# A change to a kernel

A Trainium2 kernel in raw Bass. Each change is traced through the code before it is run; then its result is given, and at the end why.

## The inputs

From the reference program:

~~~python
D_MODEL = 1024
BATCH = 1
SEQ = 1024
DEPTH = 2
N_A = max(1, DEPTH // 2)
N_B = DEPTH - N_A
D_CONV = D_MODEL
CONV_K = 3
N_HEADS = 16
HEAD_DIM = D_MODEL // N_HEADS
D_ATTN = N_HEADS * HEAD_DIM
Q_BLOCK = 128
EPS = 1e-6
DEPTH_2 = 1
CHUNK = 64
POOL_WINDOWS = (2, 4, 8, 16)
N_POOL_GROUPS = len(POOL_WINDOWS)
POOL_GROUP_DIM = D_MODEL // 8
POOL_DIM = N_POOL_GROUPS * POOL_GROUP_DIM
N_HEADS_2 = 8
HEAD_DIM_2 = D_MODEL // 16
V_HEAD_DIM = 2 * HEAD_DIM_2
QK_DIM = N_HEADS_2 * 2 * HEAD_DIM_2
V_DIM = N_HEADS_2 * V_HEAD_DIM
IN_DIM = POOL_DIM + 2 * QK_DIM + V_DIM
D_FF = 4 * D_MODEL
N_BRANCHES = 2
_drawn_inputs = setup_inputs
def setup_inputs(seed=0):
    out = dict(first_inputs(seed))
    for name, value in second_inputs(seed + 1).items():
        if name != "x":
            out[name + "_2"] = value
    return out
def setup_inputs(seed=0):
    import zlib
    import numpy as np
    out = dict(_drawn_inputs(seed))
    spreads = {}
    factors = {'a_mod_b': 3.24,
     'a_norm_g': 3.092,
     'kv_mod_b': 8.0,
     'kv_norm_g': 8.0,
     'b_mod_b': 7.354,
     'b_norm_g': 8.0,
     'g_k_2': 3.519,
     'g_sub_2': 2.973,
     'b_gate_2': 8.0,
     'pool_scale_2': 3.918}
    for name, (base, spread) in spreads.items():
        noise = np.random.default_rng([zlib.crc32(name.encode()), seed]).standard_normal(out[name].shape)
        drawn = base * np.exp(spread * noise) if base else spread * noise
        out[name] = __import__('jax').numpy.asarray(drawn.astype(out[name].dtype))
    for name, factor in factors.items():
        out[name] = (out[name] * factor).astype(out[name].dtype)
    return out
~~~

## The kernel

This version passes the check below. Parts that the changes do not touch are left out, as marked.

~~~python
from contextlib import ExitStack
import numpy as np
import concourse.bass as bass
from concourse import mybir
F32 = mybir.dt.float32
F32R = mybir.dt.float32r
ALU = mybir.AluOpType
ACT = mybir.ActivationFunctionType
AX_X = mybir.AxisListType.X
ds = bass.ds
P = 128
D = 1024
S = 1024
KT = D // P
ST = S // P
HALF = 512
# ... lines 17 to 19 left out
HD = 64
BIG = 2.0 ** 100
# ... lines 22 to 57 left out
_USES = (("ain", 16, 16, 0), ("aout", 4, 4, 0), ("kv", 8, 8, 8), ("qz", 0, 65, 64),
         ("bout", 4, 4, 0), ("pool", 2 - C_POOL % 2, 2 - (C_POOL + 1) % 2, 0), ("ga", 3, 2, 0), ("gp", 8, 8, 0),
         ("qkv2", 23 + GA_LATE, 1, 0), ("ab", 4, 4, 0), ("wo", 3 + C_WO % 2, 4 - C_WO % 2, 1), ("ff", 16, 16, 0))
# ... lines 61 to 67 left out
def out_pair(name, base, c):
    if name == "wo":
        return (2, 0) if c == 0 else ((base + c) % 2, (c - 1) // 2)
    return (base + c) % 2, c // 2
FILL = {name: KT * n for n, name in enumerate(("a", "kv", "qz", "y", "mix", "ab", "ffn"))}
# ... lines 73 to 76 left out
        self.eng, self.sem, self.n = eng, sem, 0
# ... lines 78 to 127 left out
def block_kernel(nc, xt, cb, vecs, consts, mods, wst, out):
    with ExitStack() as ctx:
        def sem(name):
            return ctx.enter_context(nc.semaphore(name))
        at = [nc.sbuf_base]
        def place(name, cols, dt=F32, where=at):
            where[0] = (where[0] + 127) // 128 * 128
            t = nc.alloc_sbuf_tensor_at(name, [P, cols], dt, offset=where[0])
            where[0] += cols * 4
            assert where[0] <= nc.sbuf_usable_end, (name, where[0] - nc.sbuf_usable_end)
            return t
        X_AT = at[0]
        X = place("X", KT * S)
        at[0] = (at[0] + 127) // 128 * 128
        HH = place("HH", KT * S, F32R)
        HL_AT = at[0]
        HL = place("HL", KT * S, F32R)
        WR0 = place("WR0", D)
        WR0_AT = at[0] - 4 * D
        WH = [place(f"WH{i}", D, F32R) for i in range(2)]
        WH_AT = [at[0] - 8 * D, at[0] - 4 * D]
        WL = [place(f"WL{i}", D, F32R) for i in range(2)]
        WL_AT = [at[0] - 8 * D, at[0] - 4 * D]
        VEC = place("VEC", NV)
        at[0] = (at[0] + 127) // 128 * 128
        MOD_AT = at[0]
        MOD = place("MOD", N_MODS)
# ... lines 155 to 162 stand in the diff
        EPSQ = place("EPSQ", 1)
        GFE = place("GFE", KT)
        NLAM = place("NLAM", 1)
        GQ8 = place("GQ8", 1)
        GS8 = place("GS8", 1)
        ATT0 = at[0]
        TMP, TMP_AT = [], []
        for i in range(5):
            cols = S + (0 if i in (2, 3) else PADW)
            TMP.append(place(f"TMP{i}", cols))
            TMP_AT.append(at[0] - 4 * cols)
        T = [t[:, 0:S] for t in TMP]
        TP = TMP[4][:, PADW:]
        SCR0 = at[0]
        CB = T[1]
        MRAW = nc.alloc_sbuf_tensor_at("MRAW", [P, 2 * KT * D], F32, offset=(SCR0 + 127) // 128 * 128)
        MR = [T[0], nc.alloc_sbuf_tensor_at("MR1", [P, D], F32, offset=(SCR0 + 127) // 128 * 128 + 4 * S * 7)[:, :]]
        XSQ = nc.alloc_sbuf_tensor_at("XSQ", [P, KT * S], F32, offset=HL_AT)
        WR1 = nc.alloc_sbuf_tensor_at("WR1", [P, D], F32, offset=HL_AT - 4 * S)
        AE = [nc.alloc_sbuf_tensor_at(f"AE{i}", [P, S], F32, offset=(SCR0 + 127) // 128 * 128 + 4 * S * (6 + i)) for i in range(2)]
        WR3 = nc.alloc_sbuf_tensor_at("WR3", [P, D], F32, offset=(SCR0 + 127) // 128 * 128 + 4 * S)
# ... lines 184 to 188 left out
        VS = place("VS", S, F32, r)
        VST = place("VST", S, F32, r)
        r = [SCR0]
        YPH = place("YPH", 4 * S, F32R, r)
        YPL = place("YPL", 4 * S, F32R, r)
        MXH = place("MXH", 4 * S, F32R, r)
        MXL = place("MXL", 4 * S, F32R, r)
        RS2 = nc.alloc_sbuf_tensor_at("RS2", [P, S], F32, offset=SCR0 + 7 * 4 * S)
        r = [ATT0]
        bQH, bQL = ([place(f"b{n}{i}", S, F32R, r) for i in range(2)] for n in ("QH", "QL"))
        bZS = [place(f"bZS{i}", S, F32, r) for i in range(2)]
        bB = [[place(f"bB{i}{h}", S, F32, r) for h in range(2)] for i in range(2)]
        bC = [place(f"bC{i}", S + 8, F32, r) for i in range(2)]
        bN = [place(f"bN{h}", S, F32, r) for h in range(2)]
# ... lines 203 to 208 stand in the diff
        dAT = [nc.alloc_sbuf_tensor_at(f"dAT{i}", [P, 2 * S], F32, offset=XAT + 8 * S * i) for i in range(2)]
        bAT = [[nc.alloc_sbuf_tensor_at(f"bAT{i}{h}", [P, 2 * S], F32, offset=XAT + 8 * S * (2 * i + h)) for h in range(2)]
               for i in range(2)]
        r = [ATT0]
        slots = (ATT0 + 127) // 128 * 128
        STG = {name: [nc.alloc_sbuf_tensor_at(f"STG{name}{i}", [P, S], F32, offset=at + 4 * S * n)
                      for i, n in enumerate(places)]
               for name, at, places in (("y", (B_KV + 127) // 128 * 128, (0, 2, 4, 6)), ("ab", slots, (0, 2, 4, 6)))}
        r = [ATT0]
        ATT = (ATT0 + 127) // 128 * 128
        dQH, dQL, dKH, dKL = ([place(f"d{n}{i}", S, F32R, r) for i in range(2)] for n in ("QH", "QL", "KH", "KL"))
        dV, dVR = ([place(f"d{n}{i}", S, F32, r) for i in range(2)] for n in ("V", "VR"))
        GAS = [nc.alloc_sbuf_tensor_at(f"GAS{i}", [P, S], F32, offset=ATT + (8 + 2 * i) * 4 * S) for i in range(2)]
        raw_at = [[ATT + (2 * n + i) * 4 * S for i in range(2)] for n in (1, 3)]
        dQR, dKR = ([nc.alloc_sbuf_tensor_at(f"d{n}{i}", [P, S], F32, offset=a[i]) for i in range(2)]
                         for n, a in zip(("QR", "KR"), raw_at))
        dSQ, dRS, dP1 = (place("d" + n, S, F32, r) for n in ("SQ", "RS", "P1"))
        dOT = [place(f"dOT{i}", S, F32, r) for i in range(2)]
        dP0 = [place(f"dP0{i}", S, F32, r) for i in range(2)]
        dBIAS = [place(f"dBIAS{i}", S, F32, r) for i in range(2)]
        def at_bytes(name, offset, cols, dt=F32):
            return nc.alloc_sbuf_tensor_at(name, [P, cols], dt, offset=offset)
        U_RAW = [[kt_at(XAT, 4 * i + m) for m in range(2)] for i in range(2)]
        U_RAW = [[at_bytes(f"uRAW{i}{m}", a, D) for m, a in enumerate(pair)] for i, pair in enumerate(U_RAW)]
        u_slots = (TMP_AT[0], kt_at(XAT, 2), kt_at(XAT, 3), WR0_AT, WH_AT[1], WL_AT[1], TMP_AT[2])
# ... lines 234 to 255 left out
        PS = ctx.enter_context(nc.psum_tensor("PS", [P, 8 * HALF], F32))
        PAIR = [PS[:, p * S:(p + 1) * S] for p in range(4)]
# ... lines 258 to 269 left out
        def turned_blocks(n, base=TB):
            return PS[:, base:base + n * P].rearrange("p (k q) -> p k q", q=P)
# ... lines 272 to 286 left out
        def up_bank(i):
            return PS[:, U_BANK[i] * HALF:(U_BANK[i] + 1) * HALF]
# ... lines 289 to 306 left out
        ld_c = sem("ld_c")
# ... lines 308 to 345 left out
        kv_kh = sem("kv_kh")
        kv_read = sem("kv_read")
        kv_raw_hi = sem("kv_raw_hi")
        kv_raw_lo = sem("kv_raw_lo")
        kv_raw_read = sem("kv_raw_read")
        v_first = sem("v_first")
        st_k = sem("st_k")
        st_v = sem("st_v")
        b_ld = sem("b_ld")
        b_sg = sem("b_sg")
        b_qh = sem("b_qh")
        b_s = sem("b_s")
        b_c = sem("b_c")
        b_dn = sem("b_dn")
# ... lines 360 to 365 stand in the diff
        b_av = sem("b_av")
        b_o = sem("b_o")
        b_st = sem("b_st")
        raw_hi = sem("raw_hi")
        raw_lo = sem("raw_lo")
        p_mx = sem("p_mx")
        p_last = sem("p_last")
        p_mh = sem("p_mh")
        p_ml = sem("p_ml")
        p_g = sem("p_g")
        p_yh = sem("p_yh")
        p_yl = sem("p_yl")
        gp_st = sem("gp_st")
        ga_st = sem("ga_st")
# ... lines 380 to 433 left out
        def _(sp):
# ... lines 435 to 445 left out
            sp.dma_start(VEC[:, :], vecs).then_inc(ld_c, 16)
            sp.dma_start(WR0[:, :], wst[0]).then_inc(ld_w, 16)
            sp.dma_start(WR1[:, :], wst[1]).then_inc(ld_w1, 16)
            for g in range(4):
                sp.dma_start(X[:, 2 * g * S:2 * (g + 1) * S], xt[:, 2 * g * S:2 * (g + 1) * S]).then_inc(ld_x[g], 16)
                if g == 0:
                    sp.dma_start(IDF[:, :], consts[:, K_ID:K_ID + P]).then_inc(ld_c, 16)
                    sp.dma_start(TRF[:, :], consts[:, K_TRI:K_TRI + P]).then_inc(ld_c, 16)
# ... lines 454 to 511 left out
            def operand_back(src, name, first=0, last=KT - 2):
                for k in range(first, last):
                    if k >= 4:
                        sp.wait_ge(f_lo, FILL[name] + k - 3)
                    sp.dma_start(STG[name][k % 4][:, :], src[k]).then_inc(back[k % 4], 16)
# ... lines 517 to 577 left out
            operand_back(y_d, "ab", 0, 4)
            for n in range(GA_LATE):
                if n < 2:
                    load_moved(C_AB + n)
                sp.wait_ge(free[0], USED["ab"][0] - GA_LATE + n + 1)
                sp.dma_start(g_a[GA_FIRST + n], GAS[n % 2][:, :]).then_inc(ga_late[n % 2], 16)
            operand_back(y_d, "ab", 4)
# ... lines 585 to 588 left out
            sp.wait_ge(f_lo, FILL["ab"] + KT - 2)
# ... lines 590 to 607 left out
            def load_down(t):
                e, m = t // PASS, t % PASS
                for n in range(2):
                    at = C_FF + e // 2 * 2 * KT + KT + 2 * m + n
                    cols = slice(e % 2 * HALF, (e % 2 + 1) * HALF)
# ... lines 613 to 694 left out
        def _(pe):
            def mm3(dst0, lh, ll, RH, RL, k, start, stop):
                for l, rr, a, z in ((lh, RH, start, False), (lh, RL, False, False), (ll, RH, False, stop)):
                    for q in (0, HALF):
                        last = pe.matmul(PS[:, dst0 + q:dst0 + q + HALF], l, rr[:, k * S + q:k * S + q + HALF],
                                         start=a, stop=z)
                return last
            def step(c, slot, pair, RH, RL, k, nk=KT, read=None):
# ... lines 703 to 705 left out
                b = slice(k * P, (k + 1) * P)
# ... lines 707 to 717 left out
            def two_chunks(c, slots, pairs, used, operand, RH=HH, RL=HL, between=None):
                pe.wait_ge(free[pairs[0]], used[0])
                for k in range(KT):
                    pe.wait_ge(operand[0], operand[1] + (k + 1))
                    step(c, slots[0], pairs[0], RH, RL, k)
                    if k == 1:
                        pe.wait_ge(free[pairs[1]], used[1])
                    if 1 <= k <= 5:
                        step(c + 1, slots[1], pairs[1], RH, RL, k - 1)
                for k in range(5, KT):
                    if k == KT - 1 and between:
                        between()
                    step(c + 1, slots[1], pairs[1], RH, RL, k)
            def chunks(name, base, n, RH, RL, operand=None, first=0):
                u = USED[name]
                with pe.Fori(first, n // 2) as i:
                    for m in range(2):
                        s = (base + m) % 2
                        chunk(2 * i + (base + m), s, s, i + u[s], RH, RL, operand=operand if m == 0 else None)
            def sum_squares(added, acc, dst=2 * S):
                pe.wait_ge(sq_added, added)
                for h in (0, HALF):
                    last = pe.matmul(PS[:, dst + h:dst + h + HALF], ONES[:, :], acc[:, h:h + HALF], start=True, stop=True)
                last.then_inc(ss, 1)
            pe.wait_ge(s_const, 1)
            for k in range(0, KT, 2):
                pe.wait_ge(sq_pair, k // 2 + 1)
                for h in (0, HALF):
                    last = pe.matmul(PS[:, 2 * S + h:2 * S + h + HALF], ONES[:, :], kt(XSQ, k)[:, h:h + HALF],
# ... lines 747 to 749 left out
            def input_chunks(j, first=False):
                if first:
# ... lines 752 to 755 left out
                    for k in range(KT):
                        pe.wait_ge(a_raw_lo, k + 1)
                        for m in range(2):
                            for half in (WH[m], WL[m]):
                                pe.matmul(PS[:, 3 * S + m * HALF:3 * S + m * HALF + 1], half[:, k * P:(k + 1) * P].bitcast(F32),
# ... lines 761 to 772 left out
            for k in range(KT):
                pe.wait_ge(kv_raw_lo, k + 1)
                if k == KT - 1:
                    for kk in range(KT):
                        for half in (WH[0], WL[0]):
                            pe.matmul(PS[:, 3 * S:3 * S + 1], half[:, kk * P:(kk + 1) * P].bitcast(F32),
# ... lines 779 to 783 left out
            def kv_chunks(i, first=False, final=False):
                def turn_values():
# ... lines 786 to 790 left out
                    for t in range(ST):
                        b = slice(t * P, (t + 1) * P)
                        last = pe.transpose(PS[:, 2 * S + t * P:2 * S + (t + 1) * P], VST[:, b], IDF[:, :])
# ... lines 794 to 809 left out
            def value_sum(t, n, V):
                for i, kb in enumerate((0, t, *range(1, t))):
                    r = 1 if kb == t else 0
                    last = pe.matmul(PS[:, OB + (2 * n + r) * P:OB + (2 * n + 2) * P], V[:, kb * P:(kb + 1) * P],
# ... lines 814 to 821 left out
            def attention_b(j, par, fill=True, first=False):
                def turn(t, h):
                    if t < 0 and first:
                        return
                    pe.wait_ge(b_a, 2 * ST * j + (2 * t + h + 1))
                    for g in range(len(GROUP_BLOCKS[t % ST])):
                        t0, h0, g0 = pair_group_two_back(t, h, g)
                        if not (first and t0 < 0):
                            pe.wait_ge(b_at[h0], NG * j + (group_index(t0) + g0 + 1))
                        base = turn_bank(t, h, g)
                        for n, kb in enumerate(blocks_of(t % ST, g)):
                            last = pe.transpose(PS[:, base + n * P:base + (n + 1) * P],
                                                bB[t % 2][h][:, kb * P:(kb + 1) * P], IDF[:, :])
                        last.then_inc(b_t, 1)
# ... lines 836 to 842 stand in the diff
                        for c0 in range(0, n, HALF):
# ... lines 844 to 855 stand in the diff
                    if not (first and t == 1):
                        pe.wait_ge(b_o, ST // 2 * j + (t - 1) // 2)
                    for h in range(2):
                        pe.wait_ge(b_at[h], NG * j + group_index(t + 1))
                    V, t = bV[par if t >= 0 else 1 - par], t % ST
                    o, end = value_bank(t)
                    for i, kb in enumerate((0, t, *range(1, t))):
                        r = 1 if kb == t else 0
                        for h in range(2):
                            last = pe.matmul(PS[h * HD:(h + 1) * HD, o + r * P:end], value_weights(V, kb, h),
                                             bAT[t // 2 % 2][h][:, (2 * kb + r) * P:(2 * kb + 2) * P],
                                             start=i == 0, stop=i == t)
                    last.then_inc(b_av, 1)
                k = 0
# ... lines 870 to 872 left out
                def steps(n):
                    nonlocal k
                    for _ in range(n):
                        half, i = k // (3 * KT), k % (3 * KT)
                        k += 1
                        ci, c0 = half // 2, half % 2 * HALF
                        c = 2 * j + (C_QZ + 1 + ci)
                        if i == 0:
# ... lines 881 to 884 left out
                            if c0 == 0:
                                weights(c)
                        l, rr = ((WH, HH), (WH, HL), (WL, HH))[i % 3]
                        kb = i // 3
                        last = pe.matmul(PS[:, 0:HALF], l[1 - ci][:, kb * P:(kb + 1) * P],
                                         rr[:, kb * S + c0:kb * S + c0 + HALF], start=i == 0, stop=i == 3 * KT - 1)
                        if i == 3 * KT - 1:
                            last.then_inc(chunk_done if c0 else b_dn, 1)
# ... lines 893 to 950 left out
            def group(g):
                b = slice(g * P, (g + 1) * P)
# ... lines 953 to 974 left out
            def group_sums(n, at=0):
                pe.wait_ge(d_sq, n)
                for h in (0, HALF):
                    last = pe.matmul(PS[:, at + h:at + h + HALF], dBD[:, :], dSQ[:, h:h + HALF], start=True, stop=True)
                last.then_inc(d_ss, 1)
            def turn_values(j, par):
                pe.wait_ge(d_v, j + 1)
                for t in range(ST):
                    b = slice(t * P, (t + 1) * P)
                    last = pe.transpose(PS[:, b], dVR[par][:, b], IDF[:, :])
                last.then_inc(d_vt, 1)
            def output_sums(n, at=OSUM):
                pe.wait_ge(d_sq, n)
                for h, o in enumerate(at):
                    last = pe.matmul(PS[:, o:o + HALF], ONES[:, :], dSQ[:, h * HALF:(h + 1) * HALF], start=True, stop=True)
# ... lines 990 to 1000 left out
            def attention_d(j, par, fill=True, first=False):
                used = 3 * j + (ud[0] + 1)
                def turn(s, g):
# ... lines 1004 to 1008 left out
                    for n, kb in enumerate(blocks_of(s % ST, g)):
                        last = pe.transpose(PS[:, TB + n * P:TB + (n + 1) * P], dP0[s % 2][:, kb * P:(kb + 1) * P], IDF[:, :])
                    last.then_inc(d_t, 1)
                def scores(s):
                    n = (s + 1) * P
                    q = slice(s * P, (s + 1) * P)
# ... lines 1015 to 1022 left out
                    for i, (l, rr) in enumerate(parts):
                        for c0 in range(0, n, HALF):
                            w = min(HALF, n - c0)
                            for m in range(2):
                                rows, base = slice(m * HD, (m + 1) * HD), (1 + m) * S
                                last = pe.matmul(PS[:, base + c0:base + c0 + w], l[par][rows, q], rr[par][rows, c0:c0 + w],
                                                 start=i == 0, stop=i == 2)
                                if i == 2 and c0 + w == n:
# ... lines 1031 to 1080 left out
                pe.wait_ge(free[0], USED["ab"][0])
                for kb in range(KT):
                    if kb == 2:
                        output_sums(3 * KT, OSUM_LAST)
                    pe.wait_ge(f_lo, FILL["ab"] + kb + 1)
# ... lines 1086 to 1095 left out
            u = USED["ab"]
# ... lines 1097 to 1109 left out
            def product(i, kps):
                for kp in kps:
                    w = slice(kp * P, (kp + 1) * P)
# ... lines 1113 to 1116 left out
            def half_squares(h):
                pe.matmul(PS[:, 7 * HALF:8 * HALF], ONES[:, :], T[1][:, h * HALF:(h + 1) * HALF],
# ... lines 1119 to 1155 left out
            def down_product(i, e):
                for kp in range(2):
                    w = slice(kp * P, (kp + 1) * P)
# ... lines 1159 to 1183 left out
        def _(act):
# ... lines 1185 to 1192 left out
            def load_ln():
                act.activation(SM[:, 15:16], EPSC[:, 0:1], ACT.Ln)
            def root(dst, src, tmp):
                links(act.activation(tmp, src, ACT.Ln, bias=EPSC[:, 0:1], scale=1.0 / D))
# ... lines 1197 to 1204 left out
            def operand_hi(name, k, own):
                if k < KT - 2:
                    times = (1 + (k % 4 < 2)) * (name == "ab") + k // 4 + 1
                    act.wait_ge(back[k % 4], 16 * times)
                src = STG[name][k % 4] if k < KT - 2 else own[k % 2]
# ... lines 1210 to 1229 left out
                    root(T[0], PAIR[2], TP)
            def first_input(k):
                if k < KT - 1:
                    act.wait_ge(a_raw_read, k + 1)
                if k == 2:
                    split_w(2, 0)
                if k == 3:
                    act.wait_ge(ld_w, 48)
                    act.wait_ge(chunk_done, 3)
                    act.activation(WH[1][:, :], WR3[:, :], ACT.Identity).then_inc(w_hi, 1)
                    for m in range(2):
                        ins = act.activation(SM[:, 12 + m:13 + m], PS[:, 3 * S + m * HALF:3 * S + m * HALF + 1], ACT.Identity)
                    ins.then_inc(a_shift, 1)
                    act.wait_ge(a_shift, 1)
# ... lines 1244 to 1252 stand in the diff
                    act.activation(T[2], PAIR[0], ACT.Identity).then_inc(free[0], 1)
                    split_w(4 * j + 2, 0)
                    split_w(4 * j + 3, 1)
                split_w(4 * j + 4, 0)
                act.wait_ge(chunk_done, 4 * j + 5)
                if first:
                    act.wait_ge(f_lo, FILL["a"] + KT)
                else:
                    act.wait_ge(free[1], 2 * j + 2)
                act.activation(T[2], PAIR[1], ACT.Sigmoid).then_inc(ain_sg, 1)
                split_w(4 * j + 5, 1)
                act.wait_ge(ain_y, j + 1)
                act.activation(kt(GH, j), T[3], ACT.Identity).then_inc(g_hi, 1)
            input_gates(0, first=True)
            with act.Fori(1, KT) as j:
                input_gates(j)
            def squares_of_new(name, base, operand=None):
                for c in range(KT):
                    s = (base + c) % 2
                    at, n = out_pair(name, base, c)
# ... lines 1273 to 1279 left out
                    split_w(base + c + 2, s)
# ... lines 1281 to 1288 left out
            def first_values(k):
# ... lines 1290 to 1292 left out
                if k == 4:
                    links(act.activation(SM[:, 12:13], PS[:, 3 * S:3 * S + 1], ACT.Identity))
# ... lines 1295 to 1333 left out
            def attention_b(j, par, fill=True, first=False):
# ... lines 1335 to 1344 left out
                def weigh(t, h):
                    n = (t + 1) * P
                    src = PS[:, (1 + h) * S:(1 + h) * S + n]
                    act.wait_ge(b_s, 2 * ST * j + (2 * t + h + 1))
                    if not (first and t == 0):
                        act.wait_ge(b_l[h], ST * j + t)
                    act.activation(bN[h][:, 0:n], src, ACT.Sigmoid, scale=-HD ** -0.5).then_inc(b_c, 1)
                    act.activation(bB[t % 2][h][:, 0:n], src, ACT.Sigmoid, scale=HD ** -0.5).then_inc(free[1 + h], 1)
                def evict(i):
                    cols = slice(i % 2 * HALF, (i % 2 + 1) * HALF)
# ... lines 1355 to 1358 left out
                    if i < 2:
                        if i == 0 and not first:
                            act.wait_ge(b_st, 16 * j)
                        act.activation(bZS[par][:, cols], PS[:, 0:HALF], ACT.Sigmoid).then_inc(b_dh, 1)
                    else:
                        act.activation(bQH[1 - par][:, cols], PS[:, 0:HALF], ACT.Identity).then_inc(b_dh, 1)
# ... lines 1365 to 1414 left out
            for g in range(1, 4):
# ... lines 1416 to 1421 left out
                else:
                    act.wait_ge(ss, 4)
                    links(act.activation(RS2[:, :], PAIR[2], ACT.Ln, bias=EPSC[:, 0:1], scale=1.0 / D))
# ... lines 1425 to 1455 left out
            def ln_d(n):
                act.wait_ge(d_ss, n)
                act.activation(dSQ[:, :], PAIR[0], ACT.Ln, bias=EPSC[:, 0:1], scale=1.0 / HD).then_inc(free[0], 1)
            def ln_outputs(n, at=OSUM):
                act.wait_ge(d_ss, n)
                for h, o in enumerate(at):
                    last = act.activation(dSQ[:, h * HALF:(h + 1) * HALF], PS[:, o:o + HALF], ACT.Ln,
                                          bias=EPSC[:, 0:1], scale=1.0 / P)
# ... lines 1464 to 1476 left out
            for n, (hi, raw) in enumerate(((dQH[0], dQR[0]), (dKH[0], dKR[0]))):
# ... lines 1478 to 1485 left out
                links(act.activation(dSQ[:, :], PAIR[2 + n], ACT.Ln, bias=EPSC[:, 0:1], scale=1.0 / HD))
# ... lines 1487 to 1497 left out
            def attention_d(j, par, fill=True, first=False):
# ... lines 1499 to 1562 left out
                if not fill:
                    stage_gate(2)
                    operand_hi("ab", 0, dOT)
# ... lines 1566 to 1568 left out
                    operand_hi("ab", 1, dOT)
# ... lines 1570 to 1572 left out
                    for k in range(2, 5):
                        operand_hi("ab", k, dOT)
                    ln_outputs(3 * KT, OSUM_LAST)
                    exp_d(3 * KT, d_lo, KT)
                    for k in range(5, KT - 1):
                        operand_hi("ab", k, dOT)
                    act.wait_ge(d_n, 3 * KT)
                    operand_hi("ab", KT - 1, dOT)
# ... lines 1581 to 1696 left out
            act.activation(TP[:, 0:HALF], PS[:, 7 * HALF:8 * HALF], ACT.Ln, bias=EPSC[:, 0:1], scale=1.0 / D).then_inc(ss_half, 1)
# ... lines 1698 to 1701 left out
            act.activation(TP[:, HALF:S], PS[:, 7 * HALF:8 * HALF], ACT.Ln, bias=EPSC[:, 0:1], scale=1.0 / D).then_inc(ss_half, 1)
# ... lines 1703 to 1739 left out
        def _(dve):
            links = Links(dve, dve_link)
            def mul_mul(dst, src, scalar, other):
                return dve.scalar_tensor_tensor(out=dst, in0=src, scalar=scalar, in1=other, op0=ALU.mult, op1=ALU.mult)
            def mul_add(dst, src, scalar, other):
                return dve.scalar_tensor_tensor(out=dst, in0=src, scalar=scalar, in1=other, op0=ALU.mult, op1=ALU.add)
            def low(dst, value, high):
                return dve.tensor_tensor(dst, value, high.bitcast(F32), ALU.subtract)
            def add_square(n, acc, src):
# ... lines 1749 to 1751 left out
                dve.tensor_tensor(acc, acc, src, ALU.add).then_inc(sq_added, 1)
            def fill_lo(name, n_rs, scale, shift=None, before=None):
                for k in range(KT + 1):
# ... lines 1755 to 1762 left out
                    if k:
# ... lines 1764 to 1768 left out
                        else:
                            lo = dve.scalar_tensor_tensor(out=kt(HL, k - 1), in0=tmp, scalar=col(MOD, shift + k - 1),
                                                          in1=hi, op0=ALU.add, op1=ALU.subtract)
                        lo.then_inc(f_lo, 1)
            def operand_lo(name, k, own):
                dve.wait_ge(f_hi, FILL[name] + k + 1)
                src = STG[name][k % 4] if k < KT - 2 else own[k % 2]
                low(kt(HL, k), src[:, :], kt(HH, k)).then_inc(f_lo, 1)
            def coefficients(a, g, c, done=False):
                ins = dve.scalar_tensor_tensor(out=COEF[:, c:c + KT], in0=MOD[:, a:a + KT], scalar=1.0,
                                               in1=VEC[:, _V[g]:_V[g] + KT], op0=ALU.add, op1=ALU.mult)
# ... lines 1780 to 1782 left out
            dve.memset(EPSC[:, :], EPS).then_inc(free[0], 1)
# ... lines 1784 to 1791 left out
            dve.tensor_tensor(CB, CB, TP, ALU.mult).then_inc(s_sc, 1)
            dve.wait_ge(s_sc, 1)
            def modulation(dst, weights):
                dve.tensor_tensor_reduce(out=weights, in0=weights, in1=CB, scale=1.0, scalar=0.0, op0=ALU.mult, op1=ALU.add,
                                         accum_out=dst).then_inc(mod_done, 1)
            def add_bias(lo, hi):
                dve.wait_ge(mod_done, hi)
                links(dve.tensor_tensor(MOD[:, lo:hi], MOD[:, lo:hi], VEC[:, _V["mod_b"] + lo:_V["mod_b"] + hi], ALU.add))
            dve.wait_ge(ld_c, 48)
            links(dve.tensor_scalar(GQ8[:, :], vec("gq"), HD ** -0.5, None, ALU.mult))
            links(dve.tensor_scalar(GS8[:, :], vec("gsub"), 1.0 - LAMBDA_INIT, None, ALU.mult))
            final_g = VEC[:, _V["final_g"]:_V["final_g"] + KT]
            links(dve.tensor_tensor(GFE[:, :], final_g, final_g, ALU.mult))
            dve.tensor_scalar(GFE[:, :], GFE[:, :], EPS, None, ALU.add).then_inc(gfe, 1)
            for k in range(0, KT, 2):
                dve.wait_ge(sq, k + 1)
                dve.tensor_tensor(kt(XSQ, k), kt(XSQ, k), kt(XSQ, k + 1), ALU.add).then_inc(sq_pair, 1)
            scale_b = MOD[:, KT:2 * KT]
            links(dve.tensor_scalar(scale_b, VEC[:, _V["mod_b"] + KT:_V["mod_b"] + 2 * KT], 1.0, None, ALU.add))
            def shift_and_scale(k):
# ... lines 1812 to 1815 left out
                dve.tensor_tensor(col(MOD, k), col(MOD, k), vec("mod_b", k), ALU.add)
                dve.scalar_tensor_tensor(out=col(COEF, k), in0=col(COEF, k), scalar=col(MOD, KT + k),
                                         in1=vec("a_g", k), op0=ALU.add, op1=ALU.mult).then_inc(a_coef, 1)
            def raw_low(k):
                dve.wait_ge(a_coef, k + 1)
                dve.wait_ge(a_raw_hi, k + 1)
                dve.scalar_tensor_tensor(out=kt(HL, k), in0=kt(X, k), scalar=col(COEF, k), in1=kt(HH, k).bitcast(F32),
                                         op0=ALU.mult, op1=ALU.subtract).then_inc(a_raw_lo, 1)
# ... lines 1824 to 1829 left out
            def first_input(k):
                if k == 2:
                    for m in range(2):
                        dve.wait_ge(chunk_done, C_AIN + m + 2)
                        dve.tensor_tensor(AE[m][:, :], PAIR[m], T[0], ALU.mult).then_inc(free[m], 1)
# ... lines 1835 to 1839 left out
            def input_products(j, first=False):
# ... lines 1841 to 1844 left out
                if first:
                    dve.wait_ge(a_shift, 1)
                    dve.wait_ge(ain_cu, 1)
                    dve.scalar_tensor_tensor(out=TP, in0=AE[0][:, :], scalar=SM[:, 12:13], in1=AE[1][:, :],
                                             op0=ALU.add, op1=ALU.mult).then_inc(ain_cu, 1)
                    dve.wait_ge(ain_cu, 2)
                else:
                    dve.wait_ge(chunk_done, 4 * j + 3)
                    dve.tensor_tensor(TP, PAIR[1], T[2], ALU.mult).then_inc(free[1], 1)
                    dve.wait_ge(free[1], 2 * j + 2)
                links(dve.tensor_scalar(T[3], TP, vec("conv", j + 2 * KT), None, ALU.mult))
# ... lines 1856 to 1860 left out
                dve.tensor_tensor(T[3], PAIR[0], T[3], ALU.mult).then_inc(free[0], 1)
# ... lines 1862 to 1866 left out
                dve.tensor_tensor(T[2], PAIR[1], T[2], ALU.mult).then_inc(free[1], 1)
                dve.wait_ge(free[0], 2 * j + 3)
                dve.wait_ge(free[1], 2 * j + 3)
                dve.tensor_tensor(T[3], T[3], T[2], ALU.mult).then_inc(ain_y, 1)
# ... lines 1871 to 1883 left out
            def new_residual(name, base, gate, operand=None):
                links(dve.memset(T[1], 0.0))
                for c in range(KT):
                    at, _ = out_pair(name, base, c)
                    dve.wait_ge(chunk_done, base + c + 2)
                    x = kt(X, c)
                    if gate is None:
                        dve.tensor_tensor(x, PAIR[at], x, ALU.add).then_inc(free[at], 1)
                    else:
                        mul_add(x, PAIR[at], col(MOD, gate + c), x).then_inc(free[at], 1)
                    if operand:
                        dve.wait_ge(f_hi, FILL["ffn"] + c + 1)
                        dve.scalar_tensor_tensor(out=kt(HL, c), in0=x, scalar=vec("ffn_g", c),
                                                 in1=kt(HH, c).bitcast(F32), op0=ALU.mult,
                                                 op1=ALU.subtract).then_inc(f_lo, 1)
                    add_square(SQ[name] + c, T[1], T[2 + c % 2])
                    if name == "aout":
                        dve.wait_ge(kv_raw_hi, c + 1)
                        dve.scalar_tensor_tensor(out=kt(HL, c), in0=x, scalar=col(COEF, KT + c), in1=kt(HH, c).bitcast(F32),
                                                 op0=ALU.mult, op1=ALU.subtract).then_inc(kv_raw_lo, 1)
            dve.wait_ge(mod_ready, 1)
            new_residual("aout", C_AOUT, 2 * KT)
            def first_scaled(k):
                if k == 3:
                    dve.wait_ge(chunk_done, C_KV + 2)
                    dve.tensor_tensor(VST[:, :], PAIR[0], T[0], ALU.mult).then_inc(free[0], 1)
            fill_lo("kv", 2, lambda k: col(COEF, KT + k), 3 * KT, before=first_scaled)
            def keys_lo(i):
                dve.wait_ge(kv_kh, i + 1)
                low(KSL[:, :], PAIR[1], KSH[:, :]).then_inc(free[1], 1)
            with dve.Fori(0, KT - 1) as i:
                keys_lo(i)
            fill_lo("qz", 2, lambda k: col(COEF, 2 * KT + k), 5 * KT, before=lambda k: keys_lo(KT - 1) if k == 4 else None)
            dve.wait_ge(f_lo, FILL["qz"] + KT)
            dve.wait_ge(st_k, KT * 32 + 32)
# ... lines 1919 to 1924 stand in the diff
            queries_lo(0, 0)
            dve.wait_ge(free[1], USED["qz"][1])
            def attention_b(j, par, fill=True, first=False):
                def turned(t):
                    if t < 0 and first:
                        return
                    if t % 2 == 0 and not (first and t < 4):
                        dve.wait_ge(b_av, ST // 2 * j + (t // 2 - 1))
                    for g in range(len(GROUP_BLOCKS[t % ST])):
                        bl = blocks_of(t % ST, g)
                        dve.wait_ge(b_t, NB * j + (pair_group(t, 1, g) + 1))
                        dve.tensor_copy(at_blocks(bAT[t // 2 % 2][1], t % 2, bl[0], bl[-1] + 1),
                                        turned_blocks(len(bl), turn_bank(t, 1, g))).then_inc(b_at[1], 1)
                def left(t, h):
                    n = (t + 1) * P
                    dve.wait_ge(b_c, 2 * ST * j + (2 * t + h + 1))
# ... lines 1941 to 1948 stand in the diff
                    b = slice((t % ST - 1) * P, (t % ST + 1) * P)
                    o, end = value_bank(t % ST)
                    y = bZS[par if t >= 0 else 1 - par][:, b]
                    if t == 1 or t == 5:
                        dve.wait_ge(b_df, 4 * j + (1 if t == 1 else 2))
                    dve.wait_ge(b_av, ST // 2 * j + (t + 1) // 2)
                    dve.tensor_tensor(y, PS[:, o:end], y, ALU.mult).then_inc(b_o, 1)
                def evict(i):
                    cols = slice(i % 2 * HALF, (i % 2 + 1) * HALF)
                    dve.wait_ge(b_dh, 4 * j + (i + 1))
                    if i < 2:
                        z = bZS[par][:, cols]
                        dve.tensor_tensor(z, PS[:, 0:HALF], z, ALU.mult).then_inc(b_df, 1)
                    else:
                        low(bQL[1 - par][:, cols], PS[:, 0:HALF], bQH[1 - par][:, cols]).then_inc(b_df, 1)
# ... lines 1964 to 1993 left out
            links(dve.tensor_tensor(COEF[:, 3 * KT:4 * KT], VEC[:, _V["final_g"]:_V["final_g"] + KT],
                                    VEC[:, _V["mix_g"]:_V["mix_g"] + KT], ALU.mult))
            dve.wait_ge(ld_xr, 16 * KT)
            for c in range(KT):
# ... lines 1998 to 2004 left out
                dve.scalar_tensor_tensor(out=kt(GL, c), in0=x, scalar=col(COEF, 3 * KT + c), in1=kt(GH, c).bitcast(F32),
                                         op0=ALU.mult, op1=ALU.subtract).then_inc(raw_lo, 1)
            dve.memset(TMP[4][:, 0:PADW], 0.0).then_inc(p_mx, 1)
            dve.wait_ge(sq_added, SQ["bout"] + 2 * KT)
            def first_pooled(k):
                if k == 2:
                    pair = C_POOL % 2
                    dve.wait_ge(chunk_done, C_POOL + 2)
                    dve.tensor_tensor(TP, PAIR[pair], T[0], ALU.mult).then_inc(free[pair], 1)
            fill_lo("mix", 3, lambda k: col(COEF, 3 * KT + k), before=first_pooled)
            links(dve.memset(TMP[1][:, 0:PADW], 0.0))
            for g, w in enumerate(POOL_W):
                c = C_POOL + g
                if g == 1:
                    dve.wait_ge(chunk_done, C_POOL + 3)
                    dve.tensor_tensor(TP, PAIR[c % 2], T[0], ALU.mult).then_inc(free[c % 2], 1)
# ... lines 2021 to 2027 left out
                while sh < w:
                    dst = TMP[1] if cur is not TMP[1] else TMP[0]
                    links(dve.tensor_tensor(dst[:, PADW:], cur[:, PADW:], cur[:, PADW - sh:PADW - sh + S], ALU.add))
                    cur, sh = dst, 2 * sh
                e = _V["edge"] + PADW * g
                links(dve.tensor_tensor(cur[:, PADW:2 * PADW], cur[:, PADW:2 * PADW], VEC[:, e:e + PADW], ALU.mult))
                dve.scalar_tensor_tensor(out=T[3], in0=cur[:, PADW:], scalar=1.0 / w, in1=TP,
                                         op0=ALU.mult, op1=ALU.subtract).then_inc(p_mx, 1)
# ... lines 2036 to 2041 left out
            for g in range(4):
                dve.wait_ge(p_yh, g + 1)
                dve.scalar_tensor_tensor(out=kt(YPL, g), in0=PAIR[GP_AT[g]], scalar=vec("pool_scale", g),
                                         in1=kt(YPH, g).bitcast(F32), op0=ALU.mult, op1=ALU.subtract).then_inc(p_yl, 1)
            s0, s1 = C_GP % 2, (C_GP + 1) % 2
            with dve.Fori(0, KT) as n:
                dve.wait_ge(free[s0], n + (USED["gp"][s0] + 1))
                dve.wait_ge(chunk_done, 2 * n + (C_GP + 3))
                dve.tensor_tensor(T[2], PAIR[s1], T[1], ALU.mult).then_inc(free[s1], 1)
                dve.wait_ge(gp_st, 16 * n + 16)
            dve.wait_ge(d_ld, 16)
            links(dve.tensor_tensor(dSQ[:, 0:HD], dRS[:, 0:HD], dRS[:, HD:2 * HD], ALU.mult))
            links(dve.tensor_tensor(dSQ[:, HD:2 * HD], dRS[:, 2 * HD:3 * HD], dRS[:, 3 * HD:4 * HD], ALU.mult))
# ... lines 2055 to 2058 left out
            dve.tensor_scalar(NLAM[:, :], NLAM[:, :], -LAMBDA_INIT, None, ALU.add).then_inc(d_lam, 1)
# ... lines 2060 to 2065 left out
            def negated(dst, src, bias, least):
                return dve.tensor_tensor_reduce(out=dst, in0=src, in1=bias, scale=-1.0, scalar=3.0e38, op0=ALU.add,
# ... lines 2068 to 2073 left out
            def attention_d(j, par, fill=True, first=False):
                nxt = 1 - par
                def outputs(s):
# ... lines 2077 to 2083 left out
                    dve.tensor_copy(dOT[par if s >= 0 else nxt][:, (t - 1) * P:(t + 1) * P], PS[:, o:o + 2 * P]).then_inc(d_o, 1)
                for s in range(ST):
# ... lines 2086 to 2093 left out
                    negated(dP1[:, 0:n], PS[:, 2 * S:2 * S + n], bias, SM[:, 3:4]).then_inc(d_max, 1)
                    negated(dP0[s % 2][:, 0:n], PS[:, S:S + n], bias, SM[:, 2:3]).then_inc(d_max, 1)
# ... lines 2096 to 2101 left out
                    links(dve.tensor_scalar(SM[:, 8:9], SM[:, 7:8], NLAM[:, 0:1], None, ALU.mult))
                    links(dve.tensor_scalar(dP1[:, 0:n], dP1[:, 0:n], SM[:, 8:9], None, ALU.mult))
# ... lines 2104 to 2116 left out
                if not fill:
                    operand_lo("ab", 0, dOT)
                    operand_lo("ab", 1, dOT)
                    outputs(ST - 1)
                    for k in range(2, KT - 1):
                        operand_lo("ab", k, dOT)
                    norm_d(dOT[par], GS8[:, 0:1], 3 * KT)
                    operand_lo("ab", KT - 1, dOT)
# ... lines 2125 to 2131 left out
            for n in range(KT):
# ... lines 2133 to 2138 left out
                dve.tensor_tensor(gate, PAIR[s], gate, ALU.mult).then_inc(free[s], 1)
                dve.wait_ge(free[s], USED["ab"][s] + n // 2 + 1)
                dve.tensor_tensor(part, part, gate, ALU.add).then_inc(ab_m, 1)
# ... lines 2142 to 2144 left out
            def add_new(c):
                at, _ = out_pair("wo", C_WO, c)
                dve.wait_ge(chunk_done, C_WO + c + 2)
                dve.tensor_tensor(kt(X, c), PAIR[at], kt(X, c), ALU.add).then_inc(free[at], 1)
# ... lines 2149 to 2199 left out
            def turn_hidden(n, first=False):
                lower, upper = slice(0, HALF), slice(HALF, S)
# ... lines 2202 to 2210 left out
            def down_sum(t, par, half, i, first=False):
# ... lines 2212 to 2215 left out
                if i == 2:
                    dve.wait_ge(ld_up[par], 32 * half + (16 * UPS + 32))
                    one, two, op = down_block(par, 1, 0), down_block(par, 1, 1), ALU.add
# ... lines 2219 to 2221 left out
            def relu_scaled(n, m):
                dve.scalar_tensor_tensor(out=UC[m][:, :], in0=UC[m][:, :], scalar=0.0, in1=TP,
                                         op0=ALU.max, op1=ALU.mult).then_inc(up_e, 1)
            def up_pair(n, first=False, second=False, last=False):
# ... lines 2226 to 2237 left out
                lower, upper = slice(0, HALF), slice(HALF, S)
# ... lines 2239 to 2244 left out
                dve.tensor_tensor(UC[0][:, lower], up_bank(1), P1C, ALU.add).then_inc(up_e, 1)
                fill(0)
                dve.wait_ge(up_p, 7 * n + 4)
                dve.tensor_tensor(U2, up_bank(3), P1C, ALU.add).then_inc(up_e, 1)
                dve.wait_ge(up_e, e + 2)
                dve.tensor_tensor(UC[0][:, upper], up_bank(2), U2, ALU.add).then_inc(up_e, 1)
# ... lines 2251 to 2253 left out
                dve.tensor_tensor(UC[0][:, upper], up_bank(4), UC[0][:, upper], ALU.add).then_inc(up_e, 1)
# ... lines 2255 to 2260 left out
                dve.tensor_tensor(U3, up_bank(5), U2, ALU.add).then_inc(up_e, 1)
# ... lines 2262 to 2264 left out
                dve.tensor_tensor(UC[1][:, upper], up_bank(2), U3, ALU.add).then_inc(up_e, 1)
                fill(3)
                dve.wait_ge(up_p, 7 * n + 7)
                dve.tensor_tensor(UC[1][:, lower], up_bank(6), U3, ALU.add).then_inc(up_e, 1)
# ... lines 2269 to 2278 left out
            def down_add(t, m, i, first=False):
# ... lines 2280 to 2282 left out
                else:
                    ins = dve.tensor_tensor(DM[m][i][:, :], up_bank(i), DM[m][i][:, :], ALU.add)
# ... lines 2285 to 2312 left out
            for m in range(PASS):
                t = DOWNS - PASS + m
                a = [x[:, :] for x in DM[m]]
                def add(i):
                    down_add(t, m, i)
                    dve.wait_ge(dn_e, 7 * t + i + 1)
                def both(dst, one, two):
                    return dve.tensor_tensor(dst, one, two, ALU.add)
                add(0)
                add(1)
                both(a[1], a[0], a[1]).then_inc(dn_o, 1)
                add(2)
                if m < PASS - 1:
                    down_sum(t + 1, (m + 1) % 2, (t + 1) // 2, 2)
                add(3)
                links(both(a[0], a[0], a[3]))
                links(both(a[3], a[0], a[2]))
                add(4)
                both(a[4], a[4], a[3]).then_inc(dn_o, 1)
                add(5)
# ... lines 2333 to 2336 left out
                add(6)
                both(a[6], a[6], a[0]).then_inc(dn_o, 1)
        @block.gpsimd
        def _(pool):
            def split_w(c, slot):
                pool.wait_ge(w_hi, c + 1)
                pool.tensor_tensor(WL[slot][:, :], WR0[:, :], WH[slot][:, :].bitcast(F32), ALU.subtract).then_inc(w_lo, 1)
            split_w(0, 0)
            pool.wait_ge(w_hi, 2)
            pool.tensor_tensor(WL[1][:, :], WR1[:, :], WH[1][:, :].bitcast(F32), ALU.subtract).then_inc(w_lo, 1)
            last = C_QZ + 2
            split_w(2, 0)
            pool.wait_ge(w_hi, 4)
            pool.tensor_tensor(WL[1][:, :], WR3[:, :], WH[1][:, :].bitcast(F32), ALU.subtract).then_inc(w_lo, 1)
            with pool.Fori(2, last // 2) as i:
                for m in range(2):
                    split_w(2 * i + m, m)
            u = USED["qz"]
# ... lines 2355 to 2364 stand in the diff
                    if t == 1:
                        split_w(2 * j + (C_QZ + 2), 0)
                    if t == (5 if fill else ST - 1):
                        split_w(2 * j + (C_QZ + 3), 1)
            attention_b(0, 0, first=True)
            with pool.Fori(0, (KT - 2) // 2) as i:
                for m in range(2):
                    attention_b(2 * i + (1 + m), 1 - m)
            attention_b(KT - 1, 1, fill=False)
            def splits(first, last):
                with pool.Fori(0, (last - first) // 2) as i:
                    for m in range(2):
                        split_w(2 * i + (first + m), (first + m) % 2)
                if (last - first) % 2:
                    split_w(last - 1, (last - 1) % 2)
            def halve_bias(par):
                pool.tensor_scalar(dBIAS[par][:, :], dBIAS[1 - par][:, :], 0.5, None, ALU.mult).then_inc(d_bias, 1)
# ... lines 2382 to 2398 left out
            def up_weights(n, par, first=False):
# ... lines 2400 to 2413 left out
                combine(2, a21, a22, ALU.add)
# ... lines 2415 to 2469 left out
def kernel(**inputs):
# ... lines 2471 to 2500 left out
    cb = np.broadcast_to(f["c"], (P, D))
# ... lines 2502 to 2522 left out
    consts[:, K_TRI:K_TRI + P] = np.where(k >= q, -BIG, 0.0)
    consts[:, K_BD:K_BD + P] = q // HD == k // HD
    consts[:, K_DIST:K_DIST + S] = np.where(np.floor_divide(rel, 64) <= q // 64, -np.abs(q - rel), -BIG)
# ... lines 2526 to 2535 left out
~~~

## The check

Each version is built for the chip and then run in the instruction-level simulator with its race detector on. The run must end, and the outputs must be finite and agree with the reference within bounds. A version can fail by a data race, a semaphore race, a deadlock, NaN or inf, wrong values, a read of memory that it has not written, or a refusal by the build. The simulator fills memory that was never written with NaN and refuses most reads of bytes that still belong to an earlier tile.

## Change 1, to the kernel above

~~~diff
--- before.py
+++ after.py
@@ -155,8 +155,7 @@
         COEF = place("COEF", 4 * KT + 32)
         IDF = place("IDF", P)
         TRF = place("TRF", P)
-        IDR = place("IDR", P, F32R)
-        TRIR = place("TRIR", P, F32R)
+        BELOW = place("BELOW", P)
         ONES = place("ONES", P)
         SM = place("SM", 16)
         EPSC = place("EPSC", 1)
@@ -203,6 +202,7 @@
         B_KV = r[0]
         bKH, bKL = ([place(f"b{n}{i}", S, F32R, r) for i in range(2)] for n in ("KH", "KL"))
         bV = [place(f"bV{i}", S, F32, r) for i in range(2)]
+        bM = place("bM", S, F32, r)
         XAT = (X_AT + 127) // 128 * 128
         def kt_at(base, k):
             return base + 4 * S * k
@@ -360,6 +360,7 @@
         b_dh = sem("b_dh")
         b_df = sem("b_df")
         b_a = sem("b_a")
+        b_m = sem("b_m")
         b_t = sem("b_t")
         b_l = [sem(f"b_l{h}") for h in range(2)]
         b_at = [sem(f"b_at{h}") for h in range(2)]
@@ -836,7 +837,6 @@
                 def scores(t):
                     n = (t + 1) * P
                     q = slice(t * P, (t + 1) * P)
-                    diag = slice(t * P, (t + 1) * P)
                     for h in range(2):
                         pe.wait_ge(free[1 + h], ST * j + (u[1 + h] + t))
                     for i, (l, rr) in enumerate(((bQH, bKH), (bQH, bKL), (bQL, bKH))):
@@ -844,12 +844,10 @@
                             w = min(HALF, n - c0)
                             for h in range(2):
                                 rows, base = slice(h * HD, (h + 1) * HD), (1 + h) * S
-                                pe.matmul(PS[:, base + c0:base + c0 + w], l[par][rows, q], rr[par][rows, c0:c0 + w],
-                                          start=i == 0, stop=i == 2 and c0 + w < n)
-                    for h in range(2):
-                        base = (1 + h) * S
-                        pe.matmul(PS[:, base + t * P:base + (t + 1) * P], IDR[:, :], TRIR[:, :],
-                                  start=False, stop=True).then_inc(b_s, 1)
+                                last = pe.matmul(PS[:, base + c0:base + c0 + w], l[par][rows, q], rr[par][rows, c0:c0 + w],
+                                                 start=i == 0, stop=i == 2)
+                                if i == 2 and c0 + w == n:
+                                    last.then_inc(b_s, 1)
                 def values(t):
                     if t < 0 and first:
                         return
@@ -1244,9 +1242,6 @@
                     act.wait_ge(free[1], 2)
                     act.activation(AE[1][:, :], AE[1][:, :], ACT.Identity, bias=SM[:, 13:14]).then_inc(ain_cu, 1)
             fill_hi("a", 0, before=first_input)
-            act.wait_ge(ld_c, 48)
-            act.activation(IDR[:, :], IDF[:, :], ACT.Identity)
-            act.activation(TRIR[:, :], TRF[:, :], ACT.Identity)
             def input_gates(j, first=False):
                 if not first:
                     act.wait_ge(chunk_done, 4 * j + 2)
@@ -1919,6 +1914,10 @@
             dve.wait_ge(st_v, KT * 16 + 16)
             for c in bC:
                 links(dve.memset(c[:, S:S + 1], 1.0))
+            links(dve.memset(bM[:, 0:S - P], 0.0))
+            links(dve.tensor_scalar(bM[:, S - P:S], TRF[:, :], -1.0 / BIG, None, ALU.mult))
+            dve.tensor_scalar(BELOW[:, :], TRF[:, :], 1.0 / BIG, 1.0, ALU.mult, ALU.add).then_inc(b_m, 1)
+            dve.wait_ge(b_m, 1)
             def queries_lo(j, par):
                 dve.wait_ge(b_qh, j + 1)
                 low(bQL[par][:, :], PAIR[3], bQH[par][:, :]).then_inc(free[1], 1)
@@ -1941,8 +1940,8 @@
                     if not (first and t == 0):
                         dve.wait_ge(b_a, 2 * ST * j + (2 * t + h - 1))
                     c = bN[h][:, 0:n][:, ::-1]
-                    dve.tensor_tensor_scan(bC[h][:, S - n:S][:, ::-1], c, EPSC[:, 0:1].broadcast_to([P, n]), 1.0,
-                                           ALU.mult, ALU.bypass).then_inc(b_l[h], 1)
+                    dve.tensor_tensor_scan(bC[h][:, S - n:S][:, ::-1], c, bM[:, S - n:S][:, ::-1], 1.0,
+                                           ALU.mult, ALU.max).then_inc(b_l[h], 1)
                 def outputs(t):
                     if t < 0 and first:
                         return
@@ -2355,10 +2354,14 @@
             def attention_b(j, par, fill=True, first=False):
                 if first:
                     pool.wait_ge(free[1], u[1])
+                    pool.wait_ge(b_m, 1)
                 for t in range(ST):
                     n = (t + 1) * P
                     for h in range(2):
                         pool.wait_ge(free[1 + h], ST * j + (u[1 + h] + t + 1))
+                        diag = bB[t % 2][h][:, t * P:n]
+                        pool.tensor_tensor(diag, diag, BELOW[:, :], ALU.mult).then_inc(b_m, 1)
+                        pool.wait_ge(b_m, 2 * ST * j + (2 * t + h + 2))
                         pool.wait_ge(b_l[h], ST * j + (t + 1))
                         b = bB[t % 2][h][:, 0:n]
                         pool.tensor_tensor(b, b, bC[h][:, S - n + 1:S + 1], ALU.mult).then_inc(b_a, 1)
~~~

### Trace

1. Hunks in order.
   - IDR and TRIR (512 bytes each) go; `BELOW = place("BELOW", P)` arrives (512 bytes). ATT0 falls by 512.
   - `bM = place("bM", S, F32, r)` follows the two bV tiles, 4096 bytes.
   - Semaphore `b_m` is new.
   - PE `scores`: the mask matmuls go, and `b_s` is incremented by the last score matmul of each h.
   - ACT: `act.wait_ge(ld_c, 48)` and the two copies into IDR and TRIR go.
   - DVE setup: bM and BELOW are written, and `b_m` rises to 1.
   - DVE scan: in1 is now bM reversed, and op1 is max.
   - Pool: one wait on `b_m`, then per (t, h) a multiply of the diagonal block of bB by BELOW, an increment and a wait.

2. Mask arithmetic. TRF holds -2^100 where k >= q, else 0. bM's last 128 columns become 1 there and -0.0 elsewhere; BELOW becomes 0 and 1. The scan goes from column n-1 down with state 1.0. Masked columns give max(1·c, 1) = 1, and the others give max(state·c, 0) = state·c, since sigmoids are not negative. The old kernel had bN = 1 and bB = 0 at masked columns, so the values match.

3. Indices. For t = 0, n = 128: `bM[:, S - n:S]` is 896:1024, all diagonal. For t = 3, n = 512: 512:1024, where 512:896 is zero and 896:1024 pairs with bN 384:512. For t = 7 it is 0:1024 against bN 0:1024. Pool's `diag = bB[t % 2][h][:, t * P:n]` is 128 wide each time, like BELOW. All of it is SBUF, so Pool may read it.

4. Does each `b_s` still fire once per h? For n = 128, i = 2, c0 = 0, w = 128: h = 0 then h = 1 fire. For n = 1024 only c0 = 512 meets `c0 + w == n`. That is two per t in the old order. The Trainium skill's tensor page says matmuls start and complete in program order, so the earlier products for that h are in. ACT then reads the pair for h = 0 while h = 1 lands in other banks.

5. Can `b_m` be met by the wrong increment? Pool first waits for 1, and only DVE can supply it. After that only Pool adds. At j = 0, t = 0, h = 0 the wait is 2; at j = 0, t = 7, h = 1 it is 17; at j = 7, t = 7, h = 1 it is 112 + 14 + 1 + 2 = 129 = 1 + 128. DVE's own wait for 1 can only follow its own increment. The value and the waits agree throughout.

6. Pool's multiply reads bB after `pool.wait_ge(free[1 + h], ...)`, which the bB activation increments. The second Pool multiply waits for the first through `b_m`. bM's writes are linked and precede DVE's wait on BELOW, so the scans see them.

7. The removed ACT wait on `ld_c`. DVE keeps `dve.wait_ge(ld_c, 48)` before it forms coefficients and reads TRF. PE's inputs from HL come from DVE after that point, and ACT's `chunk_done` waits follow those matmuls. No printed reader of TRF or IDF is left without this chain.

8. Space. Let A be ATT0 rounded up to 128. bQH, bQL, bZS and bB take 10 tiles, to A+40960. bC takes 4128 each with padding: the second ends at A+49312, and the next start is A+49408. bN ends at A+57600, which is B_KV. Four K tiles end at A+73984, the two bV at A+82176, and bM at A+86272. The existing MXL: TMP ends at A+20800, YPH starts at A+20864, and four tiles of 16384 end at A+86400. MXL already passes the bound with a higher ATT0, so bM fits.

9. Who else owns A+82176 to A+86272? MXL, the YP tiles and dBIAS belong to later phases, MRAW to an early one. But `STG` has `("y", (B_KV + 127) // 128 * 128, (0, 2, 4, 6))`. STGy3 starts at B_KV + 6·4096 = A+82176 and is 4096 bytes: byte for byte bM. This table is not in the diff.

10. Is STGy3 written while bM is live? The slots from B_KV are 0, 1 = bKH0, bKH1; 2, 3 = bKL0, bKL1; 4, 5 = bV0, bV1; 6 was unowned. STGy therefore uses exactly the par 0 tiles plus the empty slot. The last head is `attention_b(KT - 1, 1, fill=False)`, par 1, so the choice avoids what that head reads. After attention, all slots would be free and skipping the odd ones would serve nothing. "ab" uses the same 0, 2, 4, 6 at ATT, which are dQH0, dQL0, dKH0, dKL0: the same pattern.

11. In `operand_back`, only `k >= 4` waits on `f_lo`; k = 0 to 3 are issued at once, with k = 3 going to STGy3. The call for "y" on the SP queue is in lines left out, so its preceding wait is unseen. From the layout it is issued when head 6's tiles are done, during head 7.

12. In head 7 DVE still runs 16 scans reading bM; the t = 7 scans read all 1024 columns. The DMA into the same bytes waits on nothing that these scans raise, if step 10 holds, and no hunk adds such a wait: `b_m` is waited on by DVE and Pool only. The old kernel had no reader there. On data, y would replace the 0/1 mask inside the max, so the products would be wrong too.

13. Could earlier writers of that range still be pending when bM is filled? `st_k` and `st_v` are waited on just before, which settles the key and value stores. Where VS and VST start is in lines left out.

14. Forecast. The mask arithmetic, semaphore counts, PE increments and space hold. The fault is bM placed over STGy3, a prefetch slot that was free during the last head: the DMA write is unordered with DVE's scans, so a data race is expected first, ahead of any comparison of values. The remaining doubt is the unseen SP wait before the "y" loads, which might hold them until attention ends.

Verdict before the run: it fails with a data race (chance of passing: 13 in 100).

### Result

The version failed with a data race.

~~~text
RaceCondition: Single-core race (core 0)
WRITE(STGy3_124) without proper synchronization with prior op READ(bM_114) which is DVE instruction #594, but this WRITE is only synchronized with DVE instructions through #593. The current op is SDMA packets on HWDGE queue of SP (qSPDynamicHW) engines 0,1,2,3,4,5,6,7,8,9,10,11,12,13,14,15 (#211 on engine 0).
Prior Instruction I-12652 : DVE TensorScalarPtr wait:S[b_a]>=115 out=[dt.float32@bC0_104_set+1023:[[1032, 128], [-1, 384]]] in=[dt.float32@bN0_106_set+383:[[1024, 128], [-1, 384]], 1, dt.float32@bM_114_set+1023:[[1024, 128], [-1, 384]]] op0=AluOpType.mult reverse0=False op1=AluOpType.max reverse1=False apply_transpose=False is_tensor_scalar_addr=False is_scalar_tensor_tensor=True is_tensor_tensor_scan=True negate_second_output=False  update:S[b_l0]++1
Current Instruction I-585 :  SP DMACopy out=[dt.float32@STGy3_124_set:[[1024, 128], [1, 1024]]] in=[dt.float32@y_b_set+393216:[[1024, 128], [1, 1024]]] queue=qSPDynamicHW mode=Copy oob_is_err=True cce_op=AluOpType.bypass single_packet=False ant_dge_precooked=True  update:S[back3]+=16
~~~

## Trying a fix

Steps 9 to 12 found it: STGy3_124 is SP's prefetch, bM_114 is in1 of DVE scan #594, whose b_a>=115 is head 7, t = 2, h = 0. STGy3 needs bytes idle in head 7; bQL0 shares bKH0's last reader and needs no added space.

~~~diff
--- before.py
+++ after.py
@@ -214,5 +214,6 @@
         STG = {name: [nc.alloc_sbuf_tensor_at(f"STG{name}{i}", [P, S], F32, offset=at + 4 * S * n)
                       for i, n in enumerate(places)]
-               for name, at, places in (("y", (B_KV + 127) // 128 * 128, (0, 2, 4, 6)), ("ab", slots, (0, 2, 4, 6)))}
+               for name, at, places in (("y", (B_KV + 127) // 128 * 128, (0, 2, 4)), ("ab", slots, (0, 2, 4, 6)))}
+        STG["y"].append(nc.alloc_sbuf_tensor_at("STGy3", [P, S], F32, offset=slots + 4 * S * 2))
         r = [ATT0]
         ATT = (ATT0 + 127) // 128 * 128
~~~

STGy3 moves to bQL0. Head 7 reads bQL1, and head 6's last `bQL` by `bKH` products already had to precede STGy0's load, so the new slot should be ordered too. TMP2 overlaps it, but the printed squares into it follow the output products. No wait, count or footprint changes. The risk is a left-out user of that slot in head 7, or a second fault behind this race. Chance of passing: 83 in 100.

The patched version passed the check.

The run confirms that `bQL0`'s bytes can take `STGy3`, the fourth prefetch tile, and the check found no second fault behind the race; nothing was run on a chip. The try rests on left-out lines: SP's wait before the "y" loads, which must order the new load after head 6's last products, is not printed, and the pass bears it out. The patch cures the overlap and adds no wait, and gives up only the staging tile's old place. The forecast's "printed squares" is false: their writes, like `PADW`, are in left-out lines.

## Why change 1 failed

The rule is in the race message: a write must be ordered after an earlier read of the same bytes. Before the change the early load needed no such order against attention's reads for its last slot, since no attention tile owned slot 6.

A chip could be harmed too (not run): the Trainium skill's overview says engines synchronize only through semaphores, and the remaining scans of head 7 could take y as their mask.

The trace in hindsight. Steps 9 to 12 decided it, and the run bears out their order of events. One detail of step 9 is false: by step 8's own figures YPH and YPL end at A+53632, so the YP tiles do not reach bM's bytes; the verdict does not rest on it.

Step 8's TMP end of A+20800 rests on `PADW`, whose value is not printed. Steps 10 and 11 guessed the time of the "y" loads from the slot pattern, and step 14 kept that doubt; the message settles it. The patched version's pass fits steps 2 to 8, which found the mask, the counts and the space sound. The wrong products of step 12 were not shown by a run.

To carry over. When a new tile is appended to a bump-allocated region, compute its byte range and compare it with every other tile, whether placed by explicit offset, prefetch staging included, or by another bump run over the same region. For each overlap, find what orders the writes on either side against the other side's reads and writes.
